# Start-up of the kernel: queue choice and grouping of the first activation loads, length of the array warm-up, and pacing of the first row-statistic task

A Trainium2 kernel in Tile, reviewed for correctness before it was run.

## The reference

~~~python
import math
import jax
import jax.numpy as jnp
from jax import lax
import numpy as np
D_MODEL = 2048
BATCH = 1
SEQ = 256
DEPTH = 1
NSA_HEADS = 8
NSA_KV_GROUPS = 2
NSA_HPG = NSA_HEADS // NSA_KV_GROUPS
NSA_HEAD_DIM = 128
NSA_WIDTH = NSA_HEADS * NSA_HEAD_DIM
NSA_KV_WIDTH = NSA_KV_GROUPS * NSA_HEAD_DIM
CMP_BLOCK = 32
CMP_STRIDE = 16
CMP_HIDDEN = 256
SEL_BLOCK = 64
SEL_TOP_N = 16
SEL_FORCE = 1000.0
WINDOW = 512
NSA_QBLOCK = 32
GDN_HEADS = 8
GDN_HEAD_DIM = 128
GDN_WIDTH = GDN_HEADS * GDN_HEAD_DIM
CONV_WIDTH = 4
GDN_CHUNK = 64
REL_BUCKETS = 32
REL_MAX_DIST = 128
D_FF = 4 * D_MODEL
NORM_EPS = 1e-6
IN_SPLIT_SIZES = (NSA_WIDTH, 6 * NSA_KV_WIDTH, 3 * NSA_HEADS, 3 * GDN_WIDTH, GDN_WIDTH, GDN_HEADS, GDN_HEADS, 2 * D_MODEL)
IN_COLS = NSA_WIDTH + 6 * NSA_KV_WIDTH + 3 * NSA_HEADS + 3 * GDN_WIDTH + GDN_WIDTH + GDN_HEADS + GDN_HEADS + 2 * D_MODEL
kernel_name = 'hybrid_nsa_gdn_block'
def rms_norm(x, w):
    xf = x.astype(jnp.float32)
    y = xf * lax.rsqrt(jnp.mean(xf * xf, axis=-1, keepdims=True) + NORM_EPS)
    return (y * w.astype(jnp.float32)).astype(x.dtype)
def masked_softmax(s, valid):
    s = jnp.where(valid, s.astype(jnp.float32), -jnp.inf)
    m = jnp.max(s, axis=-1, keepdims=True)
    m = jnp.where(jnp.isfinite(m), m, 0.0)
    e = jnp.exp(s - m)
    return e / jnp.maximum(jnp.sum(e, axis=-1, keepdims=True), 1e-30)
def t5_bucket(dist):
    n = jnp.maximum(dist, 0)
    exact = REL_BUCKETS // 2
    nf = jnp.maximum(n, 1).astype(jnp.float32)
    large = exact + (jnp.log(nf / exact) / math.log(REL_MAX_DIST / exact) * (REL_BUCKETS - exact)).astype(jnp.int32)
    large = jnp.minimum(large, REL_BUCKETS - 1)
    return jnp.where(n < exact, n, large)
def rel_bias_grid(rel_table, dist):
    tq, tk = dist.shape
    b = rel_table[t5_bucket(dist)]
    return b.reshape(tq, tk, NSA_KV_GROUPS, NSA_HPG).transpose(2, 3, 0, 1)
def compress_tokens(kv, pe, w1, w2):
    b, s, g, dh = kv.shape
    n_sub = CMP_BLOCK // CMP_STRIDE
    n_cmp = s // CMP_STRIDE - n_sub + 1
    r = kv.reshape(b, s // CMP_STRIDE, CMP_STRIDE, g, dh)
    blocks = jnp.concatenate([r[:, j:j + n_cmp] for j in range(n_sub)], axis=2)
    blocks = blocks + pe[None, None, :, None, :]
    flat = blocks.transpose(0, 1, 3, 2, 4).reshape(b, n_cmp, g, CMP_BLOCK * dh)
    return jax.nn.gelu(flat @ w1) @ w2
def nsa_attention(q, kv, gate_logits, rel_table, pe_k, pe_v, w1_k, w2_k, w1_v, w2_v):
    b, s, _ = q.shape
    g_, j_, dh = NSA_KV_GROUPS, NSA_HPG, NSA_HEAD_DIM
    scale = dh ** -0.5
    q = q.reshape(b, s, g_, j_, dh)
    k_c, v_c, k_s, v_s, k_w, v_w = [t.reshape(b, s, g_, dh) for t in jnp.split(kv, 6, axis=-1)]
    kc = compress_tokens(k_c, pe_k, w1_k, w2_k)
    vc = compress_tokens(v_c, pe_v, w1_v, w2_v)
    n_cmp = kc.shape[1]
    n_sel = s // SEL_BLOCK
    top_n = min(SEL_TOP_N, n_sel)
    ks = k_s.reshape(b, n_sel, SEL_BLOCK, g_, dh).transpose(0, 3, 1, 2, 4)
    vs = v_s.reshape(b, n_sel, SEL_BLOCK, g_, dh).transpose(0, 3, 1, 2, 4)
    pad = ((0, 0), (WINDOW, 0), (0, 0), (0, 0))
    kw = jnp.pad(k_w, pad)
    vw = jnp.pad(v_w, pad)
    gates = jax.nn.sigmoid(gate_logits).reshape(b, s, g_, j_, 3)
    cmp_end = jnp.arange(n_cmp) * CMP_STRIDE + (CMP_BLOCK - 1)
    c_start = np.arange(n_cmp) * CMP_STRIDE
    s_start = np.arange(n_sel) * SEL_BLOCK
    cover = jnp.asarray(((c_start[:, None] <= s_start[None, :] + SEL_BLOCK - 1)
                         & (c_start[:, None] + CMP_BLOCK - 1 >= s_start[None, :])).astype(np.float32))
    sel_ids = jnp.arange(n_sel)
    rel_flat = rel_table.reshape(REL_BUCKETS, g_, j_).transpose(1, 0, 2).reshape(g_ * REL_BUCKETS, j_)
    group_off = jnp.arange(g_)[None, :, None, None, None] * REL_BUCKETS
    gather_blocks = jax.vmap(jax.vmap(lambda blk, ix: blk[ix]))
    def query_block(i):
        q0 = i * NSA_QBLOCK
        t = q0 + jnp.arange(NSA_QBLOCK)
        qb = lax.dynamic_slice_in_dim(q, q0, NSA_QBLOCK, axis=1)
        gb = lax.dynamic_slice_in_dim(gates, q0, NSA_QBLOCK, axis=1)
        dist_c = t[:, None] - cmp_end[None, :]
        s_c = jnp.einsum('btgjd,bngd->bgjtn', qb, kc) * scale + rel_bias_grid(rel_table, dist_c)
        p_c = masked_softmax(s_c, dist_c >= 0)
        o_c = jnp.einsum('bgjtn,bngd->btgjd', p_c.astype(vc.dtype), vc)
        imp = jnp.einsum('bgjtn,nm->btgm', p_c, cover)
        cur = t // SEL_BLOCK
        forced = (sel_ids[None, :] == 0) | (sel_ids[None, :] == cur[:, None]) | (sel_ids[None, :] == cur[:, None] - 1)
        causal_blk = sel_ids[None, :] <= cur[:, None]
        score = jnp.where(causal_blk[:, None, :], imp + jnp.where(forced, SEL_FORCE, 0.0)[:, None, :], -jnp.inf)
        top_val, top_idx = lax.top_k(score, top_n)
        top_idx = top_idx.transpose(0, 2, 1, 3)
        k_sel = gather_blocks(ks, top_idx)
        v_sel = gather_blocks(vs, top_idx)
        key_pos = top_idx[..., None] * SEL_BLOCK + jnp.arange(SEL_BLOCK)
        dist_s = t[None, None, :, None, None] - key_pos
        valid_s = jnp.isfinite(top_val).transpose(0, 2, 1, 3)[..., None] & (dist_s >= 0)
        bias_s = rel_flat[group_off + t5_bucket(dist_s)]
        s_s = jnp.einsum('btgjd,bgtnrd->bgjtnr', qb, k_sel) * scale + jnp.moveaxis(bias_s, -1, 2)
        n_keys = top_n * SEL_BLOCK
        p_s = masked_softmax(s_s.reshape(b, g_, j_, NSA_QBLOCK, n_keys),
                             valid_s.reshape(b, g_, 1, NSA_QBLOCK, n_keys))
        o_s = jnp.einsum('bgjtnr,bgtnrd->btgjd', p_s.reshape(s_s.shape).astype(v_sel.dtype), v_sel)
        kwb = lax.dynamic_slice_in_dim(kw, q0, WINDOW + NSA_QBLOCK, axis=1)
        vwb = lax.dynamic_slice_in_dim(vw, q0, WINDOW + NSA_QBLOCK, axis=1)
        kpos = q0 - WINDOW + jnp.arange(WINDOW + NSA_QBLOCK)
        dist_w = t[:, None] - kpos[None, :]
        valid_w = (dist_w >= 0) & (dist_w < WINDOW) & (kpos[None, :] >= 0)
        s_w = jnp.einsum('btgjd,bsgd->bgjts', qb, kwb) * scale + rel_bias_grid(rel_table, dist_w)
        p_w = masked_softmax(s_w, valid_w)
        o_w = jnp.einsum('bgjts,bsgd->btgjd', p_w.astype(vwb.dtype), vwb)
        return gb[..., 0:1] * o_c + gb[..., 1:2] * o_s + gb[..., 2:3] * o_w
    out = lax.map(query_block, jnp.arange(s // NSA_QBLOCK))
    return out.transpose(1, 0, 2, 3, 4, 5).reshape(b, s, NSA_WIDTH)
def causal_depthwise_conv(x, w):
    return lax.conv_general_dilated(x, w[:, None, :], window_strides=(1,), padding=[(CONV_WIDTH - 1, 0)],
                                    dimension_numbers=('NWC', 'WIO', 'NWC'), feature_group_count=x.shape[-1])
def l2_normalize(x):
    return x * lax.rsqrt(jnp.sum(x * x, axis=-1, keepdims=True) + NORM_EPS)
def gated_delta_rule(q, k, v, g, beta):
    b, s, h, dk = q.shape
    dv = v.shape[-1]
    c = GDN_CHUNK
    n = s // c
    q = l2_normalize(q) * dk ** -0.5
    k = l2_normalize(k)
    def chunks(t):
        return jnp.moveaxis(t.reshape(b, n, c, h, *t.shape[3:]), 3, 1)
    q, k, v, g, beta = (chunks(t) for t in (q, k, v, g, beta))
    g = jnp.cumsum(g, axis=-1)
    kb = k * beta[..., None]
    vb = v * beta[..., None]
    tri = jnp.tril(jnp.ones((c, c), dtype=bool))
    strict = jnp.tril(jnp.ones((c, c), dtype=bool), -1)
    diff = g[..., :, None] - g[..., None, :]
    decay = jnp.where(tri, jnp.exp(jnp.where(tri, diff, 0.0)), 0.0)
    lower = jnp.where(strict, jnp.einsum('bhncd,bhnsd->bhncs', kb, k) * decay, 0.0)
    eye = jnp.eye(c, dtype=q.dtype)
    tinv = lax.linalg.triangular_solve(eye + lower, jnp.broadcast_to(eye, lower.shape),
                                       left_side=True, lower=True, unit_diagonal=True)
    u = tinv @ vb
    w = tinv @ (kb * jnp.exp(g)[..., None])
    qk = jnp.einsum('bhncd,bhnsd->bhncs', q, k) * decay
    def step(state, inp):
        qn, kn, un, wn, gn, qkn = inp
        v_new = un - wn @ state
        o = (qn * jnp.exp(gn)[..., None]) @ state + qkn @ v_new
        g_last = gn[..., -1:]
        state = state * jnp.exp(g_last)[..., None] + jnp.einsum('bhck,bhcv->bhkv', kn * jnp.exp(g_last - gn)[..., None], v_new)
        return state, o
    xs = tuple(jnp.moveaxis(t, 2, 0) for t in (q, k, u, w, g, qk))
    state0 = jnp.zeros((b, h, dk, dv), q.dtype)
    _, o = lax.scan(step, state0, xs)
    return o.transpose(1, 0, 3, 2, 4).reshape(b, s, h, dv)
def gated_deltanet(qkv, z, a, bl, conv_w, a_log, dt_bias, norm_w):
    b, s, _ = qkv.shape
    dtype = qkv.dtype
    qkv = jax.nn.silu(causal_depthwise_conv(qkv, conv_w)).astype(jnp.float32)
    q, k, v = jnp.split(qkv, 3, axis=-1)
    shape = (b, s, GDN_HEADS, GDN_HEAD_DIM)
    beta = jax.nn.sigmoid(bl.astype(jnp.float32))
    g = -jnp.exp(a_log.astype(jnp.float32)) * jax.nn.softplus(a.astype(jnp.float32) + dt_bias.astype(jnp.float32))
    o = gated_delta_rule(q.reshape(shape), k.reshape(shape), v.reshape(shape), g, beta)
    o = o * lax.rsqrt(jnp.mean(o * o, axis=-1, keepdims=True) + NORM_EPS) * norm_w.astype(jnp.float32)
    o = o * jax.nn.silu(z.astype(jnp.float32)).reshape(shape)
    return o.reshape(b, s, GDN_WIDTH).astype(dtype)
def hybrid_layer(x, rel_table, ln1_w, w_in, pe_k, pe_v, w1_k, w2_k, w1_v, w2_v, conv_w, a_log, dt_bias,
                 gdn_norm_w, w_pa, w_pb, w_o, ln2_w, w_up, w_down):
    h = rms_norm(x, ln1_w)
    proj = h @ w_in
    offs = [int(o) for o in np.cumsum(IN_SPLIT_SIZES)[:-1]]
    nsa_q, nsa_kv, nsa_gate, gdn_qkv, gdn_z, gdn_a, gdn_b, merge = jnp.split(proj, offs, axis=-1)
    o_a = nsa_attention(nsa_q, nsa_kv, nsa_gate, rel_table, pe_k, pe_v, w1_k, w2_k, w1_v, w2_v)
    o_b = gated_deltanet(gdn_qkv, gdn_z, gdn_a, gdn_b, conv_w, a_log, dt_bias, gdn_norm_w)
    g_a, g_b = jnp.split(jax.nn.sigmoid(merge), 2, axis=-1)
    x = x + (g_a * (o_a @ w_pa) + g_b * (o_b @ w_pb)) @ w_o
    h = rms_norm(x, ln2_w)
    return x + jnp.square(jax.nn.relu(h @ w_up)) @ w_down
def setup_inputs(seed: int = 0) -> dict:
    key = jax.random.key(seed)
    k = jax.random.split(key, 21)
    f32 = jnp.float32
    L = DEPTH
    def normal(kk, shape, scale):
        return jax.random.normal(kk, shape, f32) * scale
    cmp_in = CMP_BLOCK * NSA_HEAD_DIM
    dt = jnp.exp(jax.random.uniform(k[12], (L, GDN_HEADS), f32, math.log(1e-3), math.log(1e-1)))
    return {
        'x': normal(k[0], (BATCH, SEQ, D_MODEL), 1.0),
        'rel_table': normal(k[1], (REL_BUCKETS, NSA_HEADS), 0.5),
        'ln1_w': 1.0 + normal(k[2], (L, D_MODEL), 0.02),
        'w_in': normal(k[3], (L, D_MODEL, IN_COLS), D_MODEL ** -0.5),
        'cmp_pe_k': normal(k[4], (L, CMP_BLOCK, NSA_HEAD_DIM), 0.1),
        'cmp_pe_v': normal(k[5], (L, CMP_BLOCK, NSA_HEAD_DIM), 0.1),
        'cmp_w1_k': normal(k[6], (L, cmp_in, CMP_HIDDEN), cmp_in ** -0.5),
        'cmp_w2_k': normal(k[7], (L, CMP_HIDDEN, NSA_HEAD_DIM), CMP_HIDDEN ** -0.5),
        'cmp_w1_v': normal(k[8], (L, cmp_in, CMP_HIDDEN), cmp_in ** -0.5),
        'cmp_w2_v': normal(k[9], (L, CMP_HIDDEN, NSA_HEAD_DIM), CMP_HIDDEN ** -0.5),
        'conv_w': normal(k[10], (L, CONV_WIDTH, 3 * GDN_WIDTH), CONV_WIDTH ** -0.5),
        'a_log': jnp.log(jax.random.uniform(k[11], (L, GDN_HEADS), f32, 1.0, 16.0)),
        'dt_bias': dt + jnp.log(-jnp.expm1(-dt)),
        'gdn_norm_w': 1.0 + normal(k[13], (L, GDN_HEAD_DIM), 0.02),
        'w_pa': normal(k[14], (L, NSA_WIDTH, D_MODEL), NSA_WIDTH ** -0.5),
        'w_pb': normal(k[15], (L, GDN_WIDTH, D_MODEL), GDN_WIDTH ** -0.5),
        'w_o': normal(k[16], (L, D_MODEL, D_MODEL), D_MODEL ** -0.5),
        'ln2_w': 1.0 + normal(k[17], (L, D_MODEL), 0.02),
        'w_up': normal(k[18], (L, D_MODEL, D_FF), D_MODEL ** -0.5),
        'w_down': normal(k[19], (L, D_FF, D_MODEL), D_FF ** -0.5),
        'ln_f_w': 1.0 + normal(k[20], (D_MODEL,), 0.02),
    }
def reference(x, rel_table, ln1_w, w_in, cmp_pe_k, cmp_pe_v, cmp_w1_k, cmp_w2_k, cmp_w1_v, cmp_w2_v, conv_w,
              a_log, dt_bias, gdn_norm_w, w_pa, w_pb, w_o, ln2_w, w_up, w_down, ln_f_w):
    for l in range(DEPTH):
        x = hybrid_layer(x, rel_table, ln1_w[l], w_in[l], cmp_pe_k[l], cmp_pe_v[l], cmp_w1_k[l], cmp_w2_k[l],
                         cmp_w1_v[l], cmp_w2_v[l], conv_w[l], a_log[l], dt_bias[l], gdn_norm_w[l],
                         w_pa[l], w_pb[l], w_o[l], ln2_w[l], w_up[l], w_down[l])
    return rms_norm(x, ln_f_w)
_drawn_inputs = setup_inputs
def setup_inputs(seed=0):
    import zlib
    import numpy as np
    out = dict(_drawn_inputs(seed))
    spreads = {}
    factors = {'ln1_w': 4.618,
     'cmp_pe_k': 23.29,
     'cmp_pe_v': 28.456,
     'gdn_norm_w': 8.0,
     'ln2_w': 12.946,
     'ln_f_w': 8.258,
     'rel_table': 3.308}
    for name, (base, spread) in spreads.items():
        noise = np.random.default_rng([zlib.crc32(name.encode()), seed]).standard_normal(out[name].shape)
        drawn = base * np.exp(spread * noise) if base else spread * noise
        out[name] = jnp.asarray(drawn.astype(out[name].dtype))
    for name, factor in factors.items():
        out[name] = (out[name] * factor).astype(out[name].dtype)
    return out
~~~

## The kernel before

This version passed the check below.

Parts that the change does not touch are left out, as marked.

~~~python
import math
from contextlib import ExitStack
import numpy as np
import concourse.bass as bass
import concourse.tile as tile
from concourse import mybir
import concourse._compat as _compat
def _warn_once_fixed(msg, *args, **kwargs):
    kwargs.pop("level", None)
_compat.warn_once_per_call_stack = _warn_once_fixed
_compat.log.warn_once_per_call_stack = _warn_once_fixed
F32 = mybir.dt.float32
FR = mybir.dt.float32r
BF = mybir.dt.bfloat16
AF = mybir.ActivationFunctionType
OP = mybir.AluOpType
AX = mybir.AxisListType
T = 256
D = 2048
KD = D // 128
H = 8
HD = 128
EPS = 1e-6
NEG = -1e30
NCMP = 15
LOOK = 6
NRAW = 6
VEC_LN, VEC_CONV, VEC_NORM, VEC_ADT, VEC_PE, VEC_W2 = 0, 48, 144, 145, 161, 225
NVEC = 737
SCALE = HD ** -0.5
class Unit:
    def __init__(self, src, gemm, evac=None, cols=2048, prep=None):
        self.src, self.gemm, self.evac, self.cols, self.prep = src, gemm, evac or {}, cols, prep
def build(tc, xt, lnv, vecs, rel, onehot, win, wsm, wc, wpab, wo, wup, wdn, out):
    nc = tc.nc
    ctx = ExitStack()
    V, S, G, PE = nc.vector, nc.scalar, nc.gpsimd, nc.tensor
    cst = ctx.enter_context(tc.tile_pool(name="cst", bufs=1))
    dram = ctx.enter_context(tc.tile_pool(name="dr", bufs=1, space=bass.MemoryType.DRAM))
    stream = ctx.enter_context(tc.tile_pool(name="stream", bufs=1))
    tmp = ctx.enter_context(tc.tile_pool(name="tmp", bufs=1))
    hold = ctx.enter_context(tc.tile_pool(name="hold", bufs=1))
    psum = ctx.enter_context(tc.tile_pool(name="psum", bufs=1, space=bass.MemoryType.PSUM))
    ctx.enter_context(tc.manual_schedule())
    def sideps(name="sp"):
        return psum.tile([128, 512], F32, name=name, tag="side", bufs=4)
    def gps(name="gp"):
        return psum.tile([128, 512], F32, name=name, tag="gemm", bufs=3)
    def act(o, i, f, **kw):
        return S.activation(o, i, f, **kw)
    raws = {}
    units = []
    blocks = []
    def load(u, q, n=2):
        un = units[u]
        w = un.cols // 4
        if q % 2 == 0:
            raws[u, q // 2] = stream.tile([128, 2 * w], F32, name="raw", tag="raw", bufs=NRAW)
        o = (q % 2) * w
        nc.sync.dma_start(out=raws[u, q // 2][:, o:o + n * w], in_=un.src[:, q * w:(q + n) * w])
    whs, wls = {}, {}
    def split(b):
        u, q = blocks[b]
        w = units[u].cols // 4
        raw = raws[u, q // 2]
        if units[u].prep:
            whs[b], wls[b] = raw, None
            return
        raw = raw[:, (q % 2) * w:(q % 2) * w + w]
        wt = stream.tile([128, 2 * w], FR, name="wt", tag="wt", bufs=LOOK + 1)
        c = 40 if units[u] is sm else w
        r, p = raw.rearrange("p (k c) -> p k c", c=c), wt.rearrange("p (k a c) -> p k a c", a=2, c=c)
        whs[b], wls[b] = (wt, None) if c < w else (wt[:, :w], wt[:, w:])
        if c < w:
            act(p[:, :, 0], r, AF.Copy)
            V.tensor_tensor(p[:, :, 1], r, p[:, :, 0].bitcast(F32), op=OP.subtract)
            return
        wh, wl = whs[b], wls[b]
        n = 2 if b == 0 else 1
        for i in range(n):
            c = slice(i * w // n, (i + 1) * w // n)
            act(wh[:, c], raw[:, c], AF.Copy)
            V.tensor_tensor(wl[:, c], raw[:, c], wh[:, c].bitcast(F32), op=OP.subtract)
            if b == 0:
                x_split(2 * i, 2)
    lnt = cst.tile([128, 3, KD], F32, name="lnt")
    nc.scalar.dma_start(out=lnt, in_=lnv)
    pool_a2 = tc.alloc_tile_pool(name="pa2", bufs=1)
    pool_x0 = tc.alloc_tile_pool(name="px0", bufs=1)
    xT = pool_x0.tile([128, KD, T], F32, name="xT")
    ln1, ln2, lnf = lnt[:, 0], lnt[:, 1], lnt[:, 2]
    xs = hold.tile([128, KD, 2 * T], FR, name="xs", tag="xs")
    vec = cst.tile([128, NVEC], F32, name="vec")
    ident = cst.tile([128, 128], F32, name="ident")
    identb = cst.tile([128, 128], BF, name="identb")
    ones = cst.tile([128, 128], F32, name="ones")
    tri = cst.tile([128, 128], F32, name="tri")
    strict = cst.tile([128, 128], F32, name="strict")
    maskneg = cst.tile([128, 128], BF, name="maskneg")
    ams = [[cst.tile([128, 2, 32 << lev], F32, name=f"am{i}{lev}") for lev in range(2)] for i in range(2)]
    bmask = cst.tile([128, 4, 32], F32, name="bmask")
    sq = cst.tile([128, 128], F32, name="sq")
    id32 = cst.tile([128, 32], F32, name="id32")
    half = cst.tile([128, 2], F32, name="half")
    mhalf = cst.tile([128, 2], F32, name="mhalf")
    pcs = [cst.tile([128, 2, 128], F32, name=f"pc{i}") for i in range(2)]
    kall = cst.tile([128, 2, 527], F32, name="kall")
    vall = cst.tile([128, 2, 2, 2, 128], F32, name="vall")
    vcp = cst.tile([128, 2, 128], F32, name="vcp")
    tabl = cst.tile([33, 8], F32, name="tabl")
    zs = cst.tile([128, T], F32, name="zs")
    R = cst.tile([128, T], F32, name="R")
    sqs = cst.tile([128, T], F32, name="sqs")
    gb = cst.tile([128, 2, 40], F32, name="gb")
    gg = cst.tile([128, 2, 8], F32, name="gg")
    eG = cst.tile([128, 8], F32, name="eG")
    neG = cst.tile([128, 8], F32, name="neG")
    eR = cst.tile([128, 8], F32, name="eR")
    tvec = dram.tile([8, 512], F32, name="tvec")
    tskew = dram.tile([128, 8, 512], F32, name="tskew")
    ldr = [[dram.tile([4, 16, 2, w], F32, name=f"ldr{i}{w}") for w in (32, 16)] for i in range(3)]
    G.memset(half, 0.5)
    def consts_pool():
        G.memset(ones, 1.0)
        G.memset(zs, 0.0)
        G.memset(mhalf, -0.5)
        warm(5)
        G.affine_select(ident, ones, pattern=[[1, 128]], compare_op=OP.is_equal, fill=0.0, base=0,
                        channel_multiplier=-1)
        G.affine_select(tri, ones, pattern=[[1, 128]], compare_op=OP.is_ge, fill=0.0, base=0,
                        channel_multiplier=-1)
        G.affine_select(strict, ones, pattern=[[-1, 128]], compare_op=OP.is_gt, fill=0.0, base=0,
                        channel_multiplier=1)
        G.affine_select(maskneg, zs[:, :128], pattern=[[1, 128]], compare_op=OP.is_ge, fill=NEG, base=0,
                        channel_multiplier=-1)
        G.tensor_copy(identb, ident)
        for i in range(2):
            for lev in range(2):
                G.memset(ams[i][lev], 0.0)
        G.memset(bmask, 0.0)
        for b in range(4):
            G.memset(bmask[32 * b:32 * b + 32, b, :], 1.0)
        G.tensor_tensor(id32, ident[:, 0:32], ident[:, 32:64], op=OP.add)
        for b in range(2, 4):
            G.tensor_tensor(id32, id32, ident[:, 32 * b:32 * b + 32], op=OP.add)
        for p in pcs:
            G.memset(p, 0.0)
    def warm(n):
        w = sideps("warm")
        for i in range(n):
            PE.matmul(w[:, :T], zs[:, :128], zs, start=(i == 0), stop=(i == n - 1))
    def row_sum(ps, sq, first, last):
        for c in range(2):
            PE.matmul(ps[c][:, :128], sq[:, c * 128:(c + 1) * 128], ones, start=first, stop=last)
    def row_pow(ps, power):
        col = tmp.tile([128, 2], F32, name="rc", tag="rc", bufs=2)
        for c in range(2):
            V.tensor_scalar(col[:, c:c + 1], ps[c][:, 0:1], 1.0 / D, EPS, op0=OP.mult, op1=OP.add)
        if power == -0.5:
            G.tensor_tensor(col, col, mhalf, op=OP.pow)
            yield
        else:
            V.reciprocal(col, col)
        dg = tmp.tile([128, 2, 128], F32, name="dg", tag="dg", bufs=1)
        for c in range(2):
            V.tensor_scalar(dg[:, c], ident, col[:, c:c + 1], None, op0=OP.mult)
        yield
        bc = sideps()
        PE.matmul(bc[:, :T], ones, dg.rearrange("p c t -> p (c t)"), start=True, stop=True)
        return bc
    def row_stat(sq, dst, power):
        ps = [sideps() for _ in range(2)]
        row_sum(ps, sq, True, True)
        bc = yield from row_pow(ps, power)
        act(dst, bc[:, :T], AF.Copy)
    tasks = []
    def spawn(gen):
        tasks.append(gen)
    def start(gen):
        tasks.append(gen)
        advance(gen)
    def advance(g):
        try:
            next(g)
        except StopIteration:
            tasks.remove(g)
    def wait(n):
        for _ in range(n):
            yield
    def step_tasks():
        cnt["step"] += 1
        for g in list(tasks):
            advance(g)
    def mm3(ps, wh, wl, rhs, M, first, last):
        for j, r in enumerate(rhs):
            PE.matmul(ps[:M, :], wh[:, j * M:(j + 1) * M], r, start=(first and j == 0), stop=False)
        for j, r in enumerate(rhs):
            PE.matmul(ps[:M, :T], wl[:, j * M:(j + 1) * M], r[:, :T], start=False, stop=(last and j == 3))
    def mm3n(ps, wh, wl, rhs, M, first, last):
        for j, r in enumerate(rhs):
            w = wh[:, j * M:(j + 1) * M]
            PE.matmul(ps[:M, :T], w, r[:, :T], start=(first and j == 0), stop=False)
            PE.matmul(ps[:M, :T], w, r[:, T:], start=False, stop=False)
            PE.matmul(ps[:M, :T], wl[:, j * M:(j + 1) * M], r[:, :T], start=False, stop=(last and j == 3))
    def dense(rhs, M=128, nq=4, tag=None, mm=mm3):
        st = {}
        def gemm(q, wh, wl):
            if q % nq == 0:
                st["ps"] = gps() if tag is None else psum.tile([128, 512], F32, name="gp", tag=tag, bufs=4 if tag == "side" else 1)
            mm(st["ps"], wh, wl, [rhs(4 * q + j) for j in range(4)], M, q % nq == 0, q % nq == nq - 1)
            return st["ps"]
        return gemm
    def small_gemm():
        st = {}
        def gemm(q, wh, wl):
            if q == 0:
                st["ps"] = sideps()
            for j in range(4):
                k = 4 * q + j
                PE.matmul(st["ps"][:80, :], wh[:, 80 * j:80 * j + 80], xs[:, k, :], start=(k == 0), stop=(k == 15))
            return st["ps"]
        return gemm
    def xsr(k):
        return xs[:, k, :]
    def psum_add(ps, M=128):
        a = tmp.tile([128, T], F32, name="a", tag="a", bufs=2)
        act(a[:M], ps[:M, T:2 * T], AF.Copy)
        t = tmp.tile([128, T], F32, name="t", tag="t", bufs=2)
        V.tensor_tensor(t[:M], ps[:M, :T], a[:M], op=OP.add)
        return t
    pools = {}
    PG1 = {0: 8, .5: 7, .25: 3, 1: 15, 2: 4}
    PG2 = {0: 4, 1: 4, 1.5: 2, 2: 5, 3: 2, 4: 2}
    def page(shape, dt=F32, name="pg", kb=1):
        return pools["a1"].tile(shape, dt, name=name, tag=f"g{int(4 * kb)}", bufs=PG1[kb])
    def pagea(shape, dt=F32, name="pg", kb=1):
        return pool_a2.tile(shape, dt, name=name, tag=f"a{int(2 * kb)}", bufs=PG2[kb])
    osp = {}
    raws_o = {}
    def head_raw(i):
        if i not in raws_o:
            raws_o[i] = hold.tile([128, 2, T], F32, name="oraw", tag=f"o{i}")
        return raws_o[i]
    def head_out(i):
        osp[i] = hold.tile([128, 2 * T], FR, name="osp", tag=f"o{i}")
        return osp[i]
    th = {}
    pp = {}
    gk, gv, gz, kc = {}, {}, {}, {}
    cnt = {"pc": 0, "at": 0, "step": 0, "last": -9, "lb": 0, "pool": 0, "heads": 0}
    done = set()
    def ev_gdn(h, which):
        def ev(ps):
            cp = page([128, T], name="cp")
            V.tensor_tensor(cp, ps[:, :T], R, op=OP.mult)
            yield
            cw = vec[:, VEC_CONV:VEC_CONV + 96].rearrange("p (u j) -> p u j", j=4)[:, which * 8 + h, :]
            y = page([128, T], name="y")
            act(y, cp, AF.Copy, scale=cw[:, 3:4])
            yield
            for d in range(1, 4):
                V.scalar_tensor_tensor(y[:, d:], cp[:, :T - d], cw[:, 3 - d:4 - d], y[:, d:], op0=OP.mult,
                                       op1=OP.add)
            yield
            e = page([128, T], name="e")
            act(e, y, AF.Tanh)
            yield
            if which == 2:
                o = gv[h] = head_raw(8 + h)[:, 0]
            else:
                if h not in gk:
                    gk[h] = head_raw(h)
                o = gk[h][:, 1 - which, :]
            V.scalar_tensor_tensor(o, e, 1.0, y, op0=OP.add, op1=OP.mult)
            if which == 2:
                spawn(gdn(h))
        return ev
    def ev_z(h):
        def ev(ps):
            z = page([128, T], name="z")
            V.scalar_tensor_tensor(z, ps[:, :T], 0.5, R, op0=OP.mult, op1=OP.mult)
            yield
            e = page([128, T], name="ez")
            act(e, z, AF.Tanh)
            yield
            gz[h] = head_raw(8 + h)[:, 1]
            V.scalar_tensor_tensor(gz[h], e, 1.0, z, op0=OP.add, op1=OP.mult)
        return ev
    def ev_small(ps):
        t = psum_add(ps, 80)
        s = page([128, T], name="sm")
        V.tensor_tensor(s[:80], t[:80], R[:80], op=OP.mult)
# ... lines 293 to 337 left out
    def gdn(h):
# ... lines 339 to 390 left out
        for b in range(4):
            for i, w in enumerate((32, 16)):
                o = 32 * b + 16 * i
                nc.sync.dma_start(out=ld[i][b], in_=lq[o:o + 16, :, 0, o:o + w])
        yield from wait(3)
        while cnt["lb"] >= 2:
# ... lines 397 to 399 left out
        for lb, l, w in zip(lbs, ld, (32, 16)):
            for b in range(4):
                nc.sync.dma_start(out=lb[32 * b:32 * b + 32].rearrange("p j c w -> p (j c w)"),
                                  in_=bass.AP(tensor=l.tensor, offset=l[b].offset,
                                              ap=[[0, 32], [1, 32 * w]]))
# ... lines 405 to 420 left out
        yield from wait(4)
        xt_ = page([128, 2, 128], name="xt")
        for c in range(2):
            V.tensor_tensor(xt_[:, c].rearrange("p (b w) -> p b w", b=4),
# ... lines 425 to 551 left out
    def cmp_gemm(kind, u):
        def gemm(q, wh, wl):
            if u == 0 and q == 0:
                cst_["ps"] = psum.tile([128, 512], F32, name="cps", tag="cmp", bufs=1)
# ... lines 556 to 602 left out
    def bias_table():
        while ("gdn", 0) not in done:
            yield
        G.memset(tabl[32:33, :], NEG)
        nc.sync.dma_start(out=tabl[:32, :], in_=rel)
        oh = pagea([33, 512], name="oh", kb=2)
        nc.sync.dma_start(out=oh, in_=onehot)
        yield from wait(4)
        p = sideps("pbt")
# ... lines 612 to 614 left out
        yield from wait(2)
        nc.sync.dma_start(out=tvec, in_=tv)
        yield from wait(4)
        for i in range(8):
            big = pagea([128, 512], name="big", kb=3)
            nc.sync.dma_start(out=big, in_=bass.AP(tensor=tvec.tensor, offset=tvec.offset + i * 512,
                                                   ap=[[0, 128], [1, 512]]))
            yield from wait(6)
            nc.sync.dma_start(out=tskew[:, i, :], in_=big)
            yield from wait(2)
        done.add("bias")
# ... lines 626 to 634 left out
    def attn(h, q):
# ... lines 636 to 642 left out
        tb = pagea([128, 384], name="tb", kb=1.5)
        nc.sync.dma_start(out=tb, in_=bass.AP(tensor=tskew.tensor, offset=tskew.offset + h * 512 + 127,
                                              ap=[[8 * 512 - 1, 128], [1, 384]]))
        yield
# ... lines 647 to 705 left out
    def ev_merge(br, dm):
        def ev(ps):
# ... lines 708 to 710 left out
            if "th" in pp:
                x = pp["th"].tile([128, T], F32, name="th", tag="th", bufs=16)
            else:
                x = cst.tile([128, T], F32, name=f"th{br}{dm}")
            th[br, dm] = x
            act(x, t, AF.Tanh, scale=0.5)
        return ev
    mt = {}
    def ev_pab(dm, hf):
        def ev(ps):
            t = psum_add(ps)
            x = th[hf, dm]
            V.scalar_tensor_tensor(x, x, 1.0, t, op0=OP.add, op1=OP.mult)
            if not hf:
                yield
            else:
                y = th[0, dm]
                V.tensor_tensor(x, x, y, op=OP.add)
                yield
                act(mt["m"][:, dm, :T], x, AF.Copy, scale=0.5)
                yield
                V.scalar_tensor_tensor(mt["m"][:, dm, T:], x, 0.5, mt["m"][:, dm, :T].bitcast(F32),
                                       op0=OP.mult, op1=OP.subtract)
        return ev
    def ev_wo(dm):
        def ev(ps):
            a = tmp.tile([128, T], F32, name="a", tag="a", bufs=2)
            act(a, ps[:, T:], AF.Copy)
            x2 = mt["x"][:, dm, :]
            V.tensor_tensor(a, a, x2, op=OP.add)
            V.tensor_tensor(x2, ps[:, :T], a, op=OP.add)
            yield
            act(mt["xs2"][:, dm, :T], x2, AF.Copy, scale=ln2[:, dm:dm + 1])
            V.scalar_tensor_tensor(mt["xs2"][:, dm, T:], x2, ln2[:, dm:dm + 1],
                                   mt["xs2"][:, dm, :T].bitcast(F32), op0=OP.mult, op1=OP.subtract)
            if dm == 0:
                G.tensor_tensor(sqs, x2, x2, op=OP.mult)
            else:
                q = tmp.tile([128, T], F32, name="q2", tag="q2", bufs=2)
                G.tensor_tensor(q, x2, x2, op=OP.mult)
                G.tensor_tensor(sqs, sqs, q, op=OP.add)
            if dm == 15:
                spawn(stat2())
        return ev
    def stat2():
        yield
        yield from row_stat(sqs, R, -1)
    def ev_up(f):
        def ev(ps):
            t = psum_add(ps)
            V.scalar_tensor_tensor(t, t, 0.0, t, op0=OP.max, op1=OP.mult)
            yield
            hh = mt["h"][f]
            act(hh[:, :T], t, AF.Copy)
            V.tensor_tensor(hh[:, T:], t, hh[:, :T].bitcast(F32), op=OP.subtract)
        return ev
    def dn_units(f, dm):
        st = {}
        def gemm(j):
            def g(q, wh, wl):
                if j == 0 and q == 0:
                    st["ps"] = gps()
                (mm3n if f == 1 and dm == KD - 1 else mm3)(
                    st["ps"], wh, wl, [mt["h"][16 * j + 4 * q + i] for i in range(4)], 128, j == 0 and q == 0,
                    j == 1 and q == 3)
                return st["ps"]
            return g
        u = 32 * f + 2 * dm
        return [Unit(wdn[u], gemm(0)), Unit(wdn[u + 1], gemm(1), {3: ev_dn(f, dm)})]
    def ev_dn(f, dm):
        def ev(ps):
            last = f == 1 and dm == KD - 1
            if last:
                t = tmp.tile([128, T], F32, name="t", tag="t", bufs=2)
                V.tensor_tensor(t, ps[:, :T], R, op=OP.mult)
            else:
                t = psum_add(ps)
                V.tensor_tensor(t, t, R, op=OP.mult)
            x2 = mt["x"][:, dm, :]
            V.tensor_tensor(x2, x2, t, op=OP.add)
            if last:
                q = tmp.tile([128, T], F32, name="q2", tag="q2", bufs=2)
                V.tensor_tensor(q, x2, x2, op=OP.mult)
                act(x2, x2, AF.Copy, scale=lnf[:, dm:dm + 1])
                warm(3)
                row_sum(mt["ps"], q, False, True)
                warm(3)
                return
            yield
            if f == 1:
                if dm == 0:
                    G.tensor_tensor(sqs, x2, x2, op=OP.mult)
                else:
                    q = tmp.tile([128, T], F32, name="q2", tag="q2", bufs=2)
                    G.tensor_tensor(q, x2, x2, op=OP.mult)
                    G.tensor_tensor(sqs, sqs, q, op=OP.add)
                yield
                act(x2, x2, AF.Copy, scale=lnf[:, dm:dm + 1])
                if dm == KD - 2:
                    yield
                    mt["ps"] = [sideps() for _ in range(2)]
                    row_sum(mt["ps"], sqs, True, False)
        return ev
    WQ, WKV, WG, WZ, WM = 0, 8, 20, 44, 52
    def U(i, ev):
        return Unit(win[i], dense(xsr, mm=mm3n), {3: ev})
    def gu(h, which):
        return U(WG + which * 8 + h, ev_gdn(h, which))
    zu = [U(WZ + h, ev_z(h)) for h in range(H)]
    sm = Unit(wsm, small_gemm(), {3: ev_small}, cols=640)
    kcu = [U(WKV + g, ev_c(0, g)) for g in range(2)]
    vcu = [U(WKV + 2 + g, ev_c(1, g)) for g in range(2)]
    ksu = {(g, w): U(WKV + 4 + 4 * w + g, ev_k(g, w)) for g in range(2) for w in range(2)}
    vsu = {(g, w): U(WKV + 6 + 4 * w + g, ev_v(g, w)) for g in range(2) for w in range(2)}
    qu = [U(WQ + h, ev_q(h)) for h in range(H)]
    cu = {(k, u): Unit(wc[4 * k + u], cmp_gemm(k, u), {3: ev_cmp(k)} if u == 3 else None, prep=cmp_prep(k, u))
          for k in range(2) for u in range(4)}
    mu = [[Unit(win[WM + 16 * br + dm], dense(xsr), {3: ev_merge(br, dm)}) for br in range(2)] for dm in range(KD)]
    pu = [Unit(wpab[dm], dense(lambda k: osp[k], nq=2), {1: ev_pab(dm, 0), 3: ev_pab(dm, 1)})
          for dm in range(KD)]
    g3 = [[gu(h, 1), gu(h, 0), gu(h, 2)] for h in range(H)]
    seq = []
    seq += g3[0] + [sm, kcu[0], kcu[1], vcu[0]]
    for h, side in enumerate([[vcu[1], zu[0]], [ksu[0, 0], zu[1]], [vsu[0, 0], zu[2]], [zu[3]], [zu[4]],
                              [zu[5]], []], 1):
        for i in range(3):
            seq += [g3[h][i]] + side[i:i + 1]
    seq += [ksu[0, 1], vsu[0, 1], ksu[1, 0], cu[0, 0], ksu[1, 1], cu[0, 1], vsu[1, 0], cu[0, 2], vsu[1, 1], cu[0, 3]]
    seq += [zu[6], zu[7], cu[1, 0], qu[0], cu[1, 1], qu[1], cu[1, 2], qu[2], cu[1, 3]] + qu[3:]
    seq += mu[0]
    nM = len(seq)
    NPRE = 8
    for dm in range(1, NPRE):
        seq += mu[dm]
    nA = len(seq)
    for dm in range(KD):
        seq.append(pu[dm])
        if dm + NPRE < KD:
            seq += mu[dm + NPRE]
    nB = len(seq)
    for dm in range(KD):
        seq.append(Unit(wo[dm], dense(lambda k: mt["m"][:, k, :]), {3: ev_wo(dm)}))
    for f in range(2):
        for t in range(32):
            seq.append(Unit(wup[32 * f + t], dense(lambda k: mt["xs2"][:, k, :]), {3: ev_up(t)}))
        for dm in range(KD):
            seq += dn_units(f, dm)
    units.extend(seq)
    NI = 4
    blocks += [(u, q) for q in range(4) for u in range(NI)]
    u = NI
    while u < len(units):
        n = 2 if units[u].prep else 1
        blocks += [(u + j, q) for q in range(4) for j in range(n)]
        u += n
    units[2].gemm = dense(xsr, tag="cmp", mm=mm3n)
    def x_split(k, n):
        for k in range(k, k + n):
            act(xs[:, k, :T], xT[:, k, :], AF.Copy, scale=ln1[:, k:k + 1])
            V.scalar_tensor_tensor(xs[:, k, T:], xT[:, k, :], ln1[:, k:k + 1], xs[:, k, :T].bitcast(F32),
                                   op0=OP.mult, op1=OP.subtract)
    def x_square(c):
        x4 = xT[:, 4 * c:4 * c + 4, :]
        act(x4, x4, AF.Square)
    def x_fold(a, n, o):
        V.tensor_tensor(xT[:, a - o:a - o + n, :], xT[:, a - o:a - o + n, :], xT[:, a:a + n, :], op=OP.add)
    def x_sum():
        x_fold(2, 2, 2)
        V.tensor_tensor(sqs, xT[:, 0], xT[:, 1], op=OP.add)
    def x_load(k, n):
        nc.sync.dma_start(out=xT[:, k:k + n, :], in_=xt[:, k:k + n, :])
    raws[0, 0] = stream.tile([128, 1024], F32, name="raw", tag="raw", bufs=NRAW)
    smraw = pool_x0.tile([128, 640], F32, name="smraw")
    nc.sync.dma_start(out=raws[0, 0][:, 0:256], in_=units[0].src[:, 0:256])
    x_load(0, 1)
    x_load(1, 1)
    nc.sync.dma_start(out=raws[0, 0][:, 256:512], in_=units[0].src[:, 256:512])
    x_load(2, 2)
    for c in range(4):
        for u in range(3):
            if u + c:
                load(u, c, 1)
            if u == 0 and c:
                x_load(4 * c, 4)
        if c == 0:
            nc.sync.dma_start(out=smraw, in_=wsm)
            raws[3, 0], raws[3, 1] = smraw[:, :320], smraw[:, 320:]
    nc.sync.dma_start(out=vec, in_=vecs)
    consts_pool()
    sqat = {5: [(x_square, 0)], 9: [(x_square, 1)], 12: [(x_fold, 4, 4, 4)], 13: [(x_square, 2)],
            17: [(x_square, 3), (x_fold, 8, 4, 8)], 18: [(x_fold, 12, 4, 12)], 19: [(x_sum,)]}
    def split_at(b):
        if b >= len(blocks):
            return
        split(b)
        if 0 < b < 4 * NI and b % NI == 0:
            x_split(4 * (b // NI), 4)
        for f, *args in sqat.get(b, ()):
            f(*args)
    act(eG[:, 0:2], half, AF.Tanh)
    for b in range(LOOK):
        split_at(b)
    def stat1():
        V.tensor_scalar(vec[:, VEC_CONV:VEC_CONV + 96], vec[:, VEC_CONV:VEC_CONV + 96], 0.5, None, op0=OP.mult)
        yield from row_stat(sqs, R, -0.5)
        spawn(bias_table())
        done.add("R")
    pend = []
    pool_b = None
    clock = 0.0
    loaded = 0
    halves = [(u, q) for u, q in blocks if q % 2 == 0]
    at = {x: b for b, x in enumerate(blocks)}
    lastq = [at[u, q + 1] + (LOOK if units[u].prep else 0) for u, q in halves if units[u] is not sm]
    halves = [x for x in halves if x[0] >= NI]
    for b, (u, q) in enumerate(blocks):
        if b == 4 * nM + 1:
            while not all(("gdn", h) in done for h in range(H)):
                step_tasks()
            pools["a1"].release()
            pp["th"] = tc.alloc_tile_pool(name="thp", bufs=1, side="right")
        if b == 4 * nA:
            while tasks:
                step_tasks()
            pool_a2.release()
            pool_b = tc.alloc_tile_pool(name="pb", bufs=1)
            mt["m"] = pool_b.tile([128, KD, 2 * T], FR, name="m", tag="m32")
        if b == 4 * nB:
            mt["xs2"] = hold.tile([128, KD, 2 * T], FR, name="xs2", tag="xs")
        if b == 4 * (nB + 16):
            hB = pool_b.tile([128, KD, 2 * T], FR, name="hB", tag="m32")
            mt["h"] = [hold.tile([128, 2 * T], FR, name="hA", tag=f"o{k}") for k in range(KD)]
            mt["h"] += [hB[:, k, :] for k in range(KD)]
        while loaded < len(halves) and lastq[max(0, loaded + 6 - NRAW)] < b + LOOK:
            load(*halves[loaded])
            loaded += 1
        if "R" in done:
            for f, ps in pend:
                start(f(ps))
            pend = []
        if b == 4 * nB:
            pp["th"].release()
            pool_x = tc.alloc_tile_pool(name="px", bufs=1, side="right")
            mt["x"] = pool_x.tile([128, KD, T], F32, name="x2")
            for c in range(4):
                nc.gpsimd.dma_start(out=mt["x"][:, 4 * c:4 * c + 4, :], in_=xt[:, 4 * c:4 * c + 4, :])
        split_at(b + LOOK)
        for n in (12, 20):
            if b + n < len(blocks):
                un = units[blocks[b + n][0]]
                if un.prep and blocks[b + n][1] == 0 and (un is cu[0, 0]) == (n == 20):
                    spawn(un.prep())
        un = units[u]
        ps = un.gemm(q, whs.pop(b), wls.pop(b))
        if b == 4 * NI:
            pool_x0.release()
            pools["a1"] = tc.alloc_tile_pool(name="pa1", bufs=1)
            spawn(stat1())
        if q in un.evac:
            pend.append((un.evac[q], ps))
        clock += 0.44 if un.prep else 1.3
        if clock >= 1.2:
            clock = 0.0
            step_tasks()
    for f, ps in pend:
        start(f(ps))
    while tasks:
        step_tasks()
    g = row_pow(mt["ps"], -0.5)
    while True:
        try:
            next(g)
        except StopIteration as e:
            bc = e.value
            break
    x2 = mt["x"]
    for i, (a, n) in enumerate(((0, 1), (1, 2), (3, 2), (5, 3), (8, 4), (12, 4))):
        V.tensor_tensor(x2[:, a:a + n, :], x2[:, a:a + n, :],
                        bc[:, :T].rearrange("p (o t) -> p o t", o=1).to_broadcast([128, n, T]), op=OP.mult)
        (nc.scalar if i % 2 else nc.sync).dma_start(out=out[:, a:a + n, :], in_=x2[:, a:a + n, :])
    pool_x.release()
    pool_b.release()
    ctx.close()
def _bucket_onehot():
    d = 255 - np.arange(512)
    n = np.maximum(d, 0)
    nf = np.maximum(n, 1).astype(np.float32)
    large = 16 + (np.log(nf / np.float32(16)) / np.float32(math.log(8)) * np.float32(16)).astype(np.int32)
    large = np.minimum(large, 31)
    b = np.where(n < 16, n, large)
    oh = np.zeros((33, 512), np.float32)
    oh[b[d >= 0], np.nonzero(d >= 0)[0]] = 1.0
    oh[32, d < 0] = 1.0
    return oh
def _units(w):
    k, n = w.shape
    return np.ascontiguousarray(w.reshape(k // 128, 128, n // 128, 128).transpose(2, 1, 0, 3)).reshape(
        n // 128, 128, k)
def _layout(inp):
    f = {k: np.asarray(v) for k, v in inp.items()}
    w_in = f["w_in"][0]
    a = {}
    a["xt"] = np.ascontiguousarray(f["x"][0].T.reshape(KD, 128, T).transpose(1, 0, 2))
    ln = np.stack([f["ln1_w"][0], f["ln2_w"][0], f["ln_f_w"]])
    a["lnv"] = np.ascontiguousarray(ln.reshape(3, KD, 128).transpose(2, 0, 1))
    v = np.zeros((128, NVEC), np.float32)
    v[:, VEC_CONV:VEC_CONV + 96] = f["conv_w"][0].reshape(4, 24, 128).transpose(2, 1, 0).reshape(128, 96)
    v[:, VEC_NORM] = f["gdn_norm_w"][0]
    v[:, VEC_ADT:VEC_ADT + 8] = f["a_log"][0][None]
    v[:, VEC_ADT + 8:VEC_ADT + 16] = f["dt_bias"][0][None]
    for i, s in enumerate("kv"):
        v[:, VEC_PE + 32 * i:VEC_PE + 32 * i + 32] = f["cmp_pe_" + s][0].T
        v[:, VEC_W2 + 256 * i:VEC_W2 + 256 * i + 256] = \
            f["cmp_w2_" + s][0].reshape(2, 128, 128).transpose(1, 0, 2).reshape(128, 256)
    a["vecs"] = v
    a["rel"] = np.ascontiguousarray(f["rel_table"])
    a["onehot"] = _bucket_onehot()
    big = np.concatenate([w_in[:, 0:2560], w_in[:, 2584:6680], w_in[:, 6696:10792]], axis=1)
    a["win"] = _units(big)
    s = np.concatenate([w_in[:, 2560:2584], w_in[:, 6680:6696]], axis=1)
    a["wsm"] = np.ascontiguousarray(s.reshape(KD, 128, 40).transpose(1, 0, 2)).reshape(128, 640)
    a["wc"] = np.concatenate([
        np.ascontiguousarray(f["cmp_w1_" + s][0].reshape(4, 8, 128, 256).transpose(0, 2, 1, 3)).reshape(4, 128, 2048)
        for s in "kv"])
    a["wpab"] = _units(np.concatenate([f["w_pa"][0], f["w_pb"][0]], axis=0))
    a["wo"] = _units(f["w_o"][0])
    a["wup"] = _units(f["w_up"][0])
    wd = _units(f["w_down"][0])
    a["wdn"] = np.ascontiguousarray(wd.reshape(KD, 128, 2, 2, 2048).transpose(2, 0, 3, 1, 4)).reshape(64, 128, 2048)
    return a
_NAMES = ["xt", "lnv", "vecs", "rel", "onehot", "win", "wsm", "wc", "wpab", "wo", "wup", "wdn"]
def kernel(**inputs):
    import concourse.bacc as _bacc
    from concourse.bass_utils import run_bass_kernel_spmd as _run
    arrays = _layout(inputs)
    nc = _bacc.Bacc("TRN2", target_bir_lowering=False, num_devices=1)
    args = [nc.dram_tensor(f"in_{n}_dram", arrays[n].shape, mybir.dt.from_np(arrays[n].dtype),
                           kind="ExternalInput").ap() for n in _NAMES]
    args.append(nc.dram_tensor("out_dram", (128, KD, T), F32, kind="ExternalOutput").ap())
    with tile.TileContext(nc) as tc:
        build(tc, *args)
    r = _run(nc, [{f"in_{n}_dram": arrays[n] for n in _NAMES}], core_ids=[0])
    got = np.asarray(r.results[0]["out_dram"])
    return np.ascontiguousarray(got.transpose(1, 0, 2).reshape(D, T).T)[None]
~~~

## The change

The change aims to shorten the start of the kernel. The first four slices of `xT` are fetched through the scalar engine's DMA queue in two transfers, so that their issue overlaps the first weight loads on the sync queue. The warm-up burst loses one matmul. The first statistic task halves the convolution weights in one step and starts its row sums a step later, so the tensor engine does not stall on `sqs`.

~~~diff
--- before.py
+++ after.py
@@ -123,9 +123,9 @@
     def consts_pool():
         G.memset(ones, 1.0)
         G.memset(zs, 0.0)
         G.memset(mhalf, -0.5)
-        warm(5)
+        warm(4)
         G.affine_select(ident, ones, pattern=[[1, 128]], compare_op=OP.is_equal, fill=0.0, base=0,
                         channel_multiplier=-1)
         G.affine_select(tri, ones, pattern=[[1, 128]], compare_op=OP.is_ge, fill=0.0, base=0,
                         channel_multiplier=-1)
@@ -876,17 +876,16 @@
         V.tensor_tensor(xT[:, a - o:a - o + n, :], xT[:, a - o:a - o + n, :], xT[:, a:a + n, :], op=OP.add)
     def x_sum():
         x_fold(2, 2, 2)
         V.tensor_tensor(sqs, xT[:, 0], xT[:, 1], op=OP.add)
-    def x_load(k, n):
-        nc.sync.dma_start(out=xT[:, k:k + n, :], in_=xt[:, k:k + n, :])
+    def x_load(k, n, q=nc.sync):
+        q.dma_start(out=xT[:, k:k + n, :], in_=xt[:, k:k + n, :])
     raws[0, 0] = stream.tile([128, 1024], F32, name="raw", tag="raw", bufs=NRAW)
     smraw = pool_x0.tile([128, 640], F32, name="smraw")
     nc.sync.dma_start(out=raws[0, 0][:, 0:256], in_=units[0].src[:, 0:256])
-    x_load(0, 1)
-    x_load(1, 1)
+    x_load(0, 2, nc.scalar)
     nc.sync.dma_start(out=raws[0, 0][:, 256:512], in_=units[0].src[:, 256:512])
-    x_load(2, 2)
+    x_load(2, 2, nc.scalar)
     for c in range(4):
         for u in range(3):
             if u + c:
                 load(u, c, 1)
@@ -911,8 +910,9 @@
     for b in range(LOOK):
         split_at(b)
     def stat1():
         V.tensor_scalar(vec[:, VEC_CONV:VEC_CONV + 96], vec[:, VEC_CONV:VEC_CONV + 96], 0.5, None, op0=OP.mult)
+        yield
         yield from row_stat(sqs, R, -0.5)
         spawn(bias_table())
         done.add("R")
     pend = []
~~~

## The check

The check is the build for the chip, then a run in the instruction-level simulator with its race detector on. The run must end, and the outputs must be finite and agree with the reference within bounds. The ways it can end:

A. it passes
B. a data race: two accesses to the same memory (SBUF, PSUM or DRAM) that nothing orders, a PSUM bank conflict among them
C. a semaphore race: a wait that different increments can meet, or an increment or clear that is not ordered with a wait and can change what the wait sees
D. deadlock or hang: instructions wait on each other for ever, whether the build finds the cycle, the simulator stops, or the run times out
E. NaN or inf turns up in an output or on the way
F. wrong values: finite, but they differ from the reference by more than the check allows
G. a read of memory that was never written or still holds another tile's data, or an access out of bounds
H. the build refuses the kernel: no space, an operand or instruction that the hardware rules do not allow, or a check of the builder such as low-precision accumulation
I. the chip stops the program with an error

## The review, before the run

**Extra `yield` in `stat1` against the PSUM slots.** This place deserves the least trust, because evacuations stay in `pend` until `"R" in done`, and tag `gemm` has only three slots.

Blocks 0–15 interleave units 0–3. Units 0 and 1 hold two `gemm` slots, unit 2 holds `cmp` and unit 3 (`sm`) holds a `side` slot. Unit 4 takes the third `gemm` slot at b=16, where `spawn(stat1())` also happens. Each of these blocks adds 1.3 to `clock`, so `step_tasks()` runs once per block.

- b=16: the `vec` scaling, then the new `yield`.
- b=17: two `sideps()`, `row_sum`, the `col` arithmetic, the `pow`, then a yield.
- b=18: `dg`, then a yield.
- b=19: the `bc` matmul, the copy into `R`, and `done.add("R")`.

At the top of b=20 the loop runs `for f, ps in pend: start(f(ps))`. `ev_gdn(0, 1)` reads unit 0's PSUM before its first yield. Only then does `un.gemm` for unit 5 ask for a fourth `gemm` tile.

The slot is therefore released by an instruction earlier in the order. One more yield would have been too many; this one fits. The wait chain is PE `bc`, ACT writes `R`, VectorE reads unit 0, PE starts unit 5. It always points backwards, so there is no cycle.

**`side` slots.** Live tiles are `sm` and two row-sum tiles, then `sm` and `bc`, at most three of `bufs=4`. The warm tile has no later access by then. The count is the same as before.

**Page pool.** Five evacuations now start together at b=20. Previously four started at b=19 and unit 4's `ev_c` at b=20.
- The three `ev_gdn` hold `cp` and `y`, six pages. `e` comes after the last read of `cp`, so they again hold six.
- `ev_small` and `ev_c` already overlapped this window. Tag `g4` has 15 slots, so a one-step shift of the other four evacuations adds little.
- The bodies of `ev_c` and most of `ev_small` are not shown, so a small doubt stays.

**Later tasks.** By the visible yields, `gdn(0)` takes its first step at b=24 instead of 23. `gdn(1)` still starts near b=52, because its evacuations were never held by `R`. The gap of 28 steps is wider than the later ones of 20 down to 12. `bias_table` waits on `("gdn", 0)`, so it moves by a step at most, and `cnt["lb"] >= 2` still limits the load buffers.

**DMA on the scalar queue.** `x_load(0, 2, nc.scalar)` and `x_load(2, 2, nc.scalar)` cover slices 0–3, and the loop with `x_load(4 * c, 4)` covers 4–15. No slice is missed or written twice.

The readers in `x_split` follow in program order, and Tile waits on each transfer's completion rather than on queue order. The Trainium skill's page "DMA: Bandwidth & Descriptors" says that SP and ACT both issue hardware-generated transfers onto the same 16 engines and that queues do not order them. The semaphore therefore matters, and Tile supplies it. The kernel already mixed the queues for `lnv` and for the final stores. `xT` is fresh memory, so these transfers wait for no earlier owner.

**Reuse of `pool_x0`.** `xT` is last read by `x_sum` at split 19, called at b=13. `smraw` is last read at split 15. The release at b=16 follows both, and the first `a1` page is written at b=20.

**`warm(4)`.** `start` is at i=0 and `stop` at i=3, on `zs`, which is memset just before. The result is never read.

**`vec`.** The halving still runs once, and before any `ev_gdn` reads `cw`.

**Numerics.** No operand, order of summation or dtype changes, so the output values should equal those of the passing version.

**Build.** The default `q=nc.sync` resolves in scope. Shapes of the merged load match on both sides, `[128, 2, 256]`.

Chances: A 92%, B 1.5%, C 0.5%, D 3%, E 0.5%, F 0.5%, G 1%, H 0.7%, I 0.3%.
Forecast: A

## The result

The version passed the check.

## An earlier try

An earlier version of this change deadlocked:

~~~text
DeadlockException: Deadlock detected!
Tile gp_555 (needed by I-556, InstMatmult from kernel.py::202) is waiting for a slot of tag 'gemm' of pool 'psum' (bufs=3); all of that tag's slots are held by gp_224, gp_242, gp_474.
Tile raw_606 (needed by I-607, InstDMACopy from kernel.py::60) is waiting for a slot of tag 'raw' (without tag= or offset=, a tile's tag is its name) of pool 'stream' (bufs=6); all of that tag's slots are held by raw_369, raw_410, raw_445, raw_469, raw_507, raw_550.
If the tiles on a line above must be live at the same time, raise bufs= for their tag or give some of them another tag.
  line 1050, in kernel: with tile.TileContext(nc) as tc:
~~~

From that version to this one:

~~~diff
--- before.py
+++ after.py
@@ -905,19 +905,19 @@
         if 0 < b < 4 * NI and b % NI == 0:
             x_split(4 * (b // NI), 4)
         for f, *args in sqat.get(b, ()):
             f(*args)
     act(eG[:, 0:2], half, AF.Tanh)
     for b in range(LOOK):
         split_at(b)
     def stat1():
         V.tensor_scalar(vec[:, VEC_CONV:VEC_CONV + 96], vec[:, VEC_CONV:VEC_CONV + 96], 0.5, None, op0=OP.mult)
-        yield from wait(2)
+        yield
         yield from row_stat(sqs, R, -0.5)
         spawn(bias_table())
         done.add("R")
     pend = []
     pool_b = None
     clock = 0.0
     loaded = 0
     halves = [(u, q) for u, q in blocks if q % 2 == 0]
     at = {x: b for b, x in enumerate(blocks)}
~~~

## Which parts matter

Each of these was run through the same check:

- the change without its part at lines 127 to 127 (from `warm(5)`) of the kernel before: passed the check
- the change without its part at lines 885 to 888 (from `x_load(0, 1)`) of the kernel before: passed the check

## Why

**The risky place: the `yield` in `stat1` against the `gemm` tag.** `gps()` gives that tag `bufs=3`. No evacuation starts until `if "R" in done:`, so every finished accumulator keeps its slot until `R` exists.

The first four `gps()` calls can be counted from `blocks` and `seq`. Units 0 and 1 call it at b=0 and b=1. Unit 2 is moved away by `units[2].gemm = dense(xsr, tag="cmp", mm=mm3n)`, and unit 3 (`sm`) uses `sideps()`. Unit 4 calls it at b=16 and unit 5 at b=20. Unit 5 asks for the fourth slot of three.

In this range each block adds 1.3 to `clock`, so `step_tasks()` runs once at the end of each block. `spawn(stat1())` happens at b=16, before that block's step.

- **Version before:** `row_sum` at b=16, `dg` at b=17, `bc` and `done.add("R")` at b=18. The pending evacuations start at the top of b=19, one block early.
- **This version, one `yield`:** `R` is written in the step of b=19. At the top of b=20, `start(f(ps))` emits the first part of `ev_gdn`, whose `V.tensor_tensor(cp, ps[:, :T], R, op=OP.mult)` is the last read of the accumulator. `un.gemm` for unit 5 comes later in the same trip. The release stands before the request, with no block to spare.

**The earlier try decides this.** With `yield from wait(2)`, everything moves one block later. In code order, unit 5's first matmul at b=20 comes first. The `bc` matmul that makes `R` comes next, in the step of b=20. The reads that free units 0 and 1 come last, at the top of b=21.

The waiter therefore stands before its holders' last reads. Those reads need `R`, and `R` needs a matmul behind the waiter on the tensor engine. The tool says the same: `gp_555` waits on `'gemm'` `(bufs=3)`, "held by gp_224, gp_242, gp_474". By the count these three are units 0, 1 and 4, and the waiter is unit 5.

The line about `raw_606` is most likely a consequence. A stopped tensor engine frees no `wt`, so later splits stop and the `raw` slots stay held. The message does not spell out this chain.

**First loads.** `x_load(0, 2, nc.scalar)`, `x_load(2, 2, nc.scalar)` and the loop's `x_load(4 * c, 4)` for c = 1 to 3 write slices 0 to 15 once each. The reads in `x_split` follow in code, and Tile makes them wait for the transfers to complete. Leaving out the second call would leave slices 2 and 3 unwritten (not run). The version without this part passed.

**Warm-up.** `warm(4)` still opens at `i == 0` and closes at `i == n - 1`. It reads `zs` after its memset, and nothing reads its result. The version without this part also passed.

**Other order.** `sqs` is complete at `x_sum`, called through `split_at` at b=13, before `row_sum` at b=17. The halving of the convolution weights precedes every `ev_gdn`, because those wait for `R`.

**Not settled.** The `yield` was not run alone. No run shows how close the page pool comes to its limit now that five evacuations start together at b=20, or whether any part makes the kernel faster.

## On a chip

The pass shows order and values, not speed: whether one warm-up matmul fewer matters depends on the activity window that the Trainium skill's page "TensorE: Matmul & The Clock Gate" describes as free-running. The two queues used for the first loads share the same DMA engines, by the skill's page "DMA: Bandwidth & Descriptors", so the gain from splitting them is also open. Nothing shown is a run on a chip.

## The review in hindsight

The review was right, and the deciding step was the trip count: `R` is ready in the step of b=19, the pending evacuations start at the top of b=20, and "Only then does `un.gemm` for unit 5 ask for a fourth `gemm` tile." It did not stop at the `yield` looking harmless. It counted who holds the three slots, including that unit 2 sits on `cmp` and `sm` on `side`.

Its sentence "One more yield would have been too many; this one fits" is what the earlier try shows: `wait(2)` deadlocks on that tag, with three holders and the fourth request waiting. The counts for the slices of `xT` and for `side` also hold. It left a small doubt over the page pool, since parts of those bodies are not shown; the pass closes it for this version.

## What to carry to other kernels

When a generator task is delayed by a step in a hand-ordered kernel, find what its result gates and list the tiles that stay held until then. Count, in code order, whether the reads that free those tiles are emitted before the next request for the same tag. Here one `yield` used up the only block of slack, and a second one built a deadlock over three slots. In a deadlock message with several lines, test each line against code order: one may only follow from another.
